# A change to a kernel

A Trainium2 kernel in Tile. Each change is traced through the code before it is run; then its result is given, and at the end why.

## The inputs

From the reference program:

~~~python
D_MODEL = 1024
BATCH = 1
SEQ = 512
DEPTH = 1
D_RNN = 1536
RNN_BLOCKS = 12
RNN_BLOCK = D_RNN // RNN_BLOCKS
RG_C = 8.0
CONV_K = 4
DN_HEADS = 8
DN_DK = 128
DN_DV = 128
DN_QK = DN_HEADS * DN_DK
DN_V = DN_HEADS * DN_DV
DN_QKV = 2 * DN_QK + DN_V
CHUNK = 64
D_FF = ((8 * D_MODEL + 3 * 256 - 1) // (3 * 256)) * 256
EPS = 1e-6
N_BA = 4 * DN_HEADS
N_GATES = 2 * D_MODEL
SPLIT_IDX = [D_RNN, 2 * D_RNN, 2 * D_RNN + DN_QKV, 2 * D_RNN + DN_QKV + DN_V,
             2 * D_RNN + DN_QKV + DN_V + N_BA]
N_IN = 2 * D_RNN + DN_QKV + DN_V + N_BA + N_GATES
kernel_name = "hybrid_rglru_gdn_parallel_encoder"
_drawn_inputs = setup_inputs
def setup_inputs(seed: int = 0) -> dict:
    key = jax.random.key(seed)
    ks = jax.random.split(key, 24)
    f32 = jnp.float32
    nrm = lambda k, shape, s: jax.random.normal(k, shape, f32) * s
    lam_u = jax.random.uniform(ks[9], (DEPTH, 2, D_RNN), f32, 0.9, 0.999) ** (1.0 / RG_C)
    dt = jnp.exp(jax.random.uniform(ks[14], (DEPTH, 2, DN_HEADS), f32, math.log(1e-3), math.log(1e-1)))
    return {
        "x": jax.random.normal(ks[0], (BATCH, SEQ, D_MODEL), f32),
        "mix_norm": 1.0 + nrm(ks[1], (DEPTH, D_MODEL), 0.02),
        "w_in": nrm(ks[2], (DEPTH, D_MODEL, N_IN), D_MODEL ** -0.5),
        "rg_conv_w": nrm(ks[3], (DEPTH, CONV_K, D_RNN), CONV_K ** -0.5),
        "rg_conv_b": nrm(ks[4], (DEPTH, D_RNN), 0.01),
        "rg_wa": nrm(ks[5], (DEPTH, 2, RNN_BLOCKS, RNN_BLOCK, RNN_BLOCK), RNN_BLOCK ** -0.5),
        "rg_ba": nrm(ks[6], (DEPTH, 2, D_RNN), 0.01),
        "rg_wx": nrm(ks[7], (DEPTH, 2, RNN_BLOCKS, RNN_BLOCK, RNN_BLOCK), RNN_BLOCK ** -0.5),
        "rg_bx": nrm(ks[8], (DEPTH, 2, D_RNN), 0.01),
        "rg_lambda": jnp.log(lam_u) - jnp.log1p(-lam_u),
        "w_rnn_proj": nrm(ks[10], (DEPTH, D_RNN, D_MODEL), D_RNN ** -0.5),
        "dn_conv_w": nrm(ks[11], (DEPTH, CONV_K, DN_QKV), CONV_K ** -0.5),
        "dn_a_log": jnp.log(jax.random.uniform(ks[12], (DEPTH, 2, DN_HEADS), f32, 1.0, 16.0)),
        "dn_dt_bias": jnp.log(jnp.expm1(dt)),
        "dn_norm": 1.0 + nrm(ks[13], (DEPTH, DN_DV), 0.02),
        "w_dn_proj": nrm(ks[15], (DEPTH, DN_V, D_MODEL), DN_V ** -0.5),
        "w_out": nrm(ks[16], (DEPTH, D_MODEL, D_MODEL), D_MODEL ** -0.5),
        "ffn_norm": 1.0 + nrm(ks[17], (DEPTH, D_MODEL), 0.02),
        "w_gate_up": nrm(ks[18], (DEPTH, D_MODEL, 2 * D_FF), D_MODEL ** -0.5),
        "w_down": nrm(ks[19], (DEPTH, D_FF, D_MODEL), D_FF ** -0.5),
        "final_norm": 1.0 + nrm(ks[20], (D_MODEL,), 0.02),
    }
def setup_inputs(seed=0):
    import zlib
    import numpy as np
    out = dict(_drawn_inputs(seed))
    spreads = {}
    factors = {'mix_norm': 3.827,
     'rg_ba': 64.0,
     'rg_bx': 59.869,
     'dn_norm': 8.0,
     'ffn_norm': 13.302,
     'final_norm': 8.762,
     'rg_conv_b': 5.351}
    for name, (base, spread) in spreads.items():
        noise = np.random.default_rng([zlib.crc32(name.encode()), seed]).standard_normal(out[name].shape)
        drawn = base * np.exp(spread * noise) if base else spread * noise
        out[name] = __import__('jax').numpy.asarray(drawn.astype(out[name].dtype))
    for name, factor in factors.items():
        out[name] = (out[name] * factor).astype(out[name].dtype)
    return out
~~~

## The kernel

This version passes the check below. Parts that the changes do not touch are left out, as marked.

~~~python
from contextlib import ExitStack
import concourse.bass as bass
import concourse.tile as tile
from concourse import mybir
from concourse._compat import with_exitstack
F32 = mybir.dt.float32
F32R = mybir.dt.float32r
BF16 = mybir.dt.bfloat16
AF = mybir.ActivationFunctionType
ALU = mybir.AluOpType
PSUM = bass.MemoryType.PSUM
DRAM = bass.MemoryType.DRAM
P = 128
D = 1024
S = 512
NT = S // P
KD = D // P
D_RNN = 1536
NB = D_RNN // P
H = 8
DQK = H * P
C_RX, C_RY, C_Q, C_K, C_V, C_Z = 0, 1536, 3072, 4096, 5120, 6144
C_BA, C_G = 7168, 7200
D_FF = 2816
NF = D_FF // P
EPS = 1e-6
@with_exitstack
def trunk(ctx: ExitStack, tc: tile.TileContext, x, mix_norm, w_in, rg_conv_w, rg_conv_b, rg_wa, rg_ba, rg_wx, rg_bx,
          rg_lambda, w_rnn_proj, dn_conv_w, dn_a_log, dn_dt_bias, dn_norm, w_dn_proj, w_out, ffn_norm, w_gate_up,
          w_down, final_norm, out):
    nc = tc.nc
    V, A, G, T = nc.vector, nc.scalar, nc.gpsimd, nc.tensor
    DQ = nc.gpsimd
    cp = ctx.enter_context(tc.tile_pool(name="cp", bufs=1))
    wp = ctx.enter_context(tc.tile_pool(name="wp", bufs=2))
    t2 = ctx.enter_context(tc.tile_pool(name="t2", bufs=12))
    t4 = ctx.enter_context(tc.tile_pool(name="t4", bufs=20))
    dn = ctx.enter_context(tc.tile_pool(name="dn", bufs=1))
    hp = ctx.enter_context(tc.tile_pool(name="hp", bufs=1))
    sp = ctx.enter_context(tc.tile_pool(name="sp", bufs=2))
    dp = ctx.enter_context(tc.tile_pool(name="dp", bufs=2, space=DRAM))
    ps = ctx.enter_context(tc.tile_pool(name="ps", bufs=3, space=PSUM))
    uid = [0]
    def nm(s):
        uid[0] += 1
        return f"{s}{uid[0]}"
    def bank(tag, bufs):
        return ps.tile([P, 512], F32, tag=tag, name=nm(tag), bufs=bufs)
    def mmb():
        return bank("mm", 3)
    def axb():
        return bank("ax", 3)
    def stb():
        return bank("st", 2)
    def two(dt=F32, shape=(P, 512)):
        return t2.tile(list(shape), dt, tag="t2", name=nm("t2_"))
    def four(dt=F32, shape=(P, 2, 512)):
        return t4.tile(list(shape), dt, tag="t4", name=nm("t4_"))
    def small(shape, tag, bufs=2, dt=F32):
        return sp.tile(list(shape), dt, tag=tag, name=nm(tag), bufs=bufs)
    def const(shape, tag, dt=F32):
        return cp.tile(list(shape), dt, tag=tag, name=tag)
    last_table = [None]
    def act(out_, in_, func, **kw):
        if last_table[0] is None:
            i = A.activation(out_, in_, func, **kw)
        else:
            with tc.issue_after(last_table[0]):
                i = A.activation(out_, in_, func, **kw)
        last_table[0] = i.ins
        return i
    def f(ap):
        return ap.bitcast(F32)
    ident = const([P, P], "ident")
    identb = const([P, P], "identb", BF16)
    upi, loi, su, sl = (const([P, P], n) for n in ("upi", "loi", "su", "sl"))
    ones = const([P, P], "ones")
    slr, sur = const([P, P], "slr", F32R), const([P, P], "sur", F32R)
    nmf, nmb = const([P, P], "nmf", BF16), const([P, P], "nmb", BF16)
    eps_t = const([P, 1], "eps_t")
    G.memset(ones, 1.0)
    G.memset(eps_t, EPS)
    for t, pat, cm, op in ((upi, 1, -1, ALU.is_ge), (su, 1, -1, ALU.is_gt), (loi, -1, 1, ALU.is_ge), (sl, -1, 1, ALU.is_gt)):
        G.affine_select(out=t, in_=ones, pattern=[[pat, P]], compare_op=op, fill=0.0, base=0, channel_multiplier=cm)
    V.tensor_tensor(ident, upi, loi, ALU.mult)
    V.tensor_copy(identb, ident)
    V.tensor_copy(slr, sl)
    V.tensor_copy(sur, su)
    V.tensor_scalar(nmf, sl, -1000.0, None, ALU.mult)
    V.tensor_scalar(nmb, su, -1000.0, None, ALU.mult)
    def load_gain(src):
        g = cp.tile([P, D], F32, tag="gain", name=nm("gain"))
        A.dma_start(g, src.partition_broadcast(P))
        return g
    def rms_rstd(src, tag):
        ssq = small([P, 1], "ssq", 4)
        junk = four(shape=(P, D))
        A.activation(junk, src, AF.Square, accum_out=ssq)
        rst = small([P, 1], "rst", 4)
        act(rst, ssq, AF.Sqrt, scale=1.0 / D, bias=eps_t)
        rin = small([P, 1], "rin", 4)
        V.reciprocal(rin, rst)
        return rin
    xs = []
    for c in range(NT):
        xc = four(shape=(P, D))
        A.dma_start(xc, x[0, c * P:(c + 1) * P, :])
        xs.append(xc)
    gain = load_gain(mix_norm[0])
    def norm_transpose(src, gain_, hh, hl, c):
        rin = rms_rstd(src, f"n{c}")
        xn = four(shape=(P, D))
        V.scalar_tensor_tensor(xn, src, rin, gain_, ALU.mult, ALU.mult)
        for g2 in range(2):
            pt = axb()
            for j in range(4):
                kt = 4 * g2 + j
                T.transpose(pt[:, j * P:(j + 1) * P], xn[:, kt * P:(kt + 1) * P], ident)
            pv = pt.rearrange("p (k t) -> p k t", k=4)
            ho = hh[:, 4 * g2:4 * g2 + 4, c * P:(c + 1) * P]
            A.copy(ho, pv)
            V.tensor_tensor(hl[:, 4 * g2:4 * g2 + 4, c * P:(c + 1) * P], pv, f(ho), ALU.subtract)
    hh = hp.tile([P, KD, S], F32R, tag="hh", name="hh1")
    hl = hp.tile([P, KD, S], F32R, tag="hl", name="hl1")
    for c in range(NT):
        norm_transpose(xs[c], gain, hh, hl, c)
    prow = two(shape=(P, 2, P))
    G.memset(prow, 0.0)
    par = const([P, 2, P], "par")
    rows = [(rg_conv_w[0], "k (b p) -> (k b) p", 48), (rg_conv_b, "o (b p) -> (o b) p", 12),
            (rg_ba[0], "d (b p) -> (d b) p", 24), (rg_bx[0], "d (b p) -> (d b) p", 24), (dn_norm, "o (b p) -> (o b) p", 1)]
    r0 = 0
    off = []
    for src, pat, n in rows:
        G.dma_start(prow[r0:r0 + n, 0, :], src.rearrange(pat, p=P))
        off.append(r0)
        r0 += n
    G.dma_start(prow[0:96, 1, :], dn_conv_w[0].rearrange("k (b p) -> (k b) p", p=P))
# ... lines 139 to 143 left out
    O_CW, O_CB, O_BA, O_BX, O_DN = off
    def pcol(i, j):
        return par[:, i, j:j + 1]
    rg_w = lambda k, b: pcol(0, O_CW + 12 * k + b)
    rg_b = lambda b: pcol(0, O_CB + b)
    dn_w = lambda k, b: pcol(1, 24 * k + b)
    zero_t = const([P, 1], "zero_t")
    G.memset(zero_t, 0.0)
    def softplus(dst, src, shape, tag):
        ab = small(shape, tag + "a", 1)
        A.activation(ab, src, AF.Abs)
        e = small(shape, tag + "e", 1)
        act(e, ab, AF.Exp, scale=-1.0)
        w = small(shape, tag + "w", 1)
        V.tensor_scalar(w, e, 1.0, None, ALU.add)
        ln = small(shape, tag + "l", 1)
        act(ln, w, AF.Ln)
        wm = small(shape, tag + "m", 1)
        V.tensor_scalar(wm, w, -1.0, None, ALU.add)
        V.tensor_tensor(wm, e, wm, ALU.subtract)
        V.reciprocal(w, w)
        V.tensor_tensor(wm, wm, w, ALU.mult)
        V.tensor_tensor(ln, ln, wm, ALU.add)
        V.scalar_tensor_tensor(dst, src, 0.0, ln, ALU.max, ALU.add)
    win = w_in[0].rearrange("(k p) n -> p k n", p=P)
    def weights(src, kk, m=P):
        raw = wp.tile([P, 8, P], F32, tag="wraw", name=nm("wraw"), bufs=3)
        hi = wp.tile([P, 8, P], F32R, tag="whi", name=nm("whi"))
        lo = wp.tile([P, 8, P], F32R, tag="wlo", name=nm("wlo"))
        nc.sync.dma_start(raw[:, :kk, :m], src)
        A.copy(hi[:, :kk, :m], raw[:, :kk, :m])
        V.tensor_tensor(lo[:, :kk, :m], raw[:, :kk, :m], f(hi[:, :kk, :m]), ALU.subtract)
        return hi, lo
    def mm3(po, hi, lo, xh, xl, kk, first, last, m=P):
        for k in range(kk):
            T.matmul(po, hi[:, k, :m], xh(k), start=first and k == 0, stop=False)
            T.matmul(po, hi[:, k, :m], xl(k), start=False, stop=False)
        for k in range(kk):
            T.matmul(po, lo[:, k, :m], xh(k), start=False, stop=last and k == kk - 1)
    def in_proj(col, m=P):
        hi, lo = weights(win[:, :, col:col + m], KD, m)
        po = mmb()
        mm3(po[:m, :], hi, lo, lambda k: hh[:, k, :], lambda k: hl[:, k, :], KD, True, True, m)
        return po
    def split(src, pair):
        A.copy(pair[:, 0, :], src)
        V.tensor_tensor(pair[:, 1, :], src, f(pair[:, 0, :]), ALU.subtract)
    def conv(po, w, bias):
        u = two()
        A.activation(u, po, AF.Identity, scale=w(2), bias=bias)
        V.scalar_tensor_tensor(u[:, 2:S], po[:, 0:S - 2], w(0), u[:, 2:S], ALU.mult, ALU.add)
        V.scalar_tensor_tensor(u[:, 1:S], po[:, 0:S - 1], w(1), u[:, 1:S], ALU.mult, ALU.add)
        V.scalar_tensor_tensor(u[:, 0:S - 1], po[:, 1:S], w(3), u[:, 0:S - 1], ALU.mult, ALU.add)
        return u
    dtb = const([P, 16], "dtb")
    alog = const([P, 16], "alog")
# ... lines 200 to 220 left out
    V.tensor_copy(cat[:, 64:88], lam)
    softplus(spt, cat, [P, 88], "sp")
    ea = const([P, 16], "ea")
    act(ea, alog, AF.Exp)
    gt = const([P, 64], "gt")
    V.scalar_tensor_tensor(gt.rearrange("p (a c) -> p a c", c=NT), spt[:, 0:64].rearrange("p (a c) -> p a c", c=NT), -1.0,
                           ea.unsqueeze(2).to_broadcast([P, 16, NT]), ALU.mult, ALU.mult)
    rgs = const([P, 24], "rgs")
    V.tensor_scalar(rgs, spt[:, 64:88], -8.0, None, ALU.mult)
    rgt = const([P, 24], "rgt")
    V.tensor_scalar(rgt, rgs, -0.5, None, ALU.mult)
    gh, gl = const([P, 64], "gh", F32R), const([P, 64], "gl", F32R)
    V.tensor_copy(gh, gt)
    V.tensor_tensor(gl, gt, f(gh), ALU.subtract)
    pg = axb()
    for d, (m1, m2) in enumerate(((upi, sl), (loi, su))):
        T.matmul(pg[:, 32 * d:32 * d + 32], m1, gt[:, 32 * d:32 * d + 32], start=True, stop=True)
        T.matmul(pg[:, 64 + 32 * d:96 + 32 * d], m2, gt[:, 32 * d:32 * d + 32], start=True, stop=True)
    T.matmul(pg[:, 128:192], ones, gt, start=True, stop=True)
    ge = const([P, 3, 64], "ge")
    act(ge.rearrange("p a b -> p (a b)"), pg[:, 0:192], AF.Exp)
    egc, elast, egl = ge[:, 0, :], ge[:, 1, :], ge[:, 2, :]
    negc = const([P, 64], "negc")
    V.tensor_scalar(negc, egc, -1.0, None, ALU.mult)
    wa = rg_wa[0].rearrange("d n k j -> k n d j")
    wx = rg_wx[0].rearrange("d n k j -> k n d j")
    yr = [None] * NB
    def rg_front(b):
        raw = wp.tile([P, 4, P], F32, tag="graw", name=nm("graw"), bufs=1)
        nc.sync.dma_start(raw[:, 0:2, :], wa[:, b])
        nc.sync.dma_start(raw[:, 2:4, :], wx[:, b])
        ghi = wp.tile([P, 4, P], F32R, tag="ghi", name=nm("ghi"), bufs=1)
        glo = wp.tile([P, 4, P], F32R, tag="glo", name=nm("glo"), bufs=1)
        A.copy(ghi, raw)
        V.tensor_tensor(glo, raw, f(ghi), ALU.subtract)
        po = in_proj(C_RX + b * P)
        u = conv(po, lambda k: rg_w(k, b), rg_b(b))
        us = four(F32R)
        split(u, us)
        r, i = four(), four()
        for q in range(4):
            d = q % 2
            pq = axb()
            T.matmul(pq, ghi[:, q, :], us[:, 0, :], start=True, stop=False)
            T.matmul(pq, ghi[:, q, :], us[:, 1, :], start=False, stop=False)
            T.matmul(pq, glo[:, q, :], us[:, 0, :], start=False, stop=True)
            dst = (r if q < 2 else i)[:, d, :]
            act(dst, pq, AF.Sigmoid, bias=pcol(0, (O_BA if q < 2 else O_BX) + 12 * d + b))
        V.tensor_tensor(i, i, u.unsqueeze(1).to_broadcast([P, 2, S]), ALU.mult)
        return r, i
    def rg_exp(b, r):
        a, th = four(), four()
        for d in range(2):
            act(a[:, d, :], r[:, d, :], AF.Exp, scale=rgs[:, 12 * d + b:12 * d + b + 1])
        for d in range(2):
            act(th[:, d, :], r[:, d, :], AF.Tanh, scale=rgt[:, 12 * d + b:12 * d + b + 1])
        return a, th
    def rg_rest(b, iu, a, th):
        act(th, th, AF.Sqrt)
        V.scalar_tensor_tensor(th, a, 1.0, th, ALU.add, ALU.mult)
        V.tensor_tensor(th, th, iu, ALU.mult)
        hs = four()
        V.tensor_tensor_scan(hs[:, 0, :], a[:, 0, :], th[:, 0, :], 0.0, ALU.mult, ALU.add)
        V.tensor_tensor_scan(hs[:, 1, ::-1], a[:, 1, ::-1], th[:, 1, ::-1], 0.0, ALU.mult, ALU.add)
        V.tensor_tensor(hs[:, 0, :], hs[:, 0, :], hs[:, 1, :], ALU.add)
        return hs
    def rg_out(b, hs):
        po = in_proj(C_RY + b * P)
        gy = two()
        act(gy, po, AF.Gelu_apprx_tanh)
        V.tensor_tensor(gy, hs[:, 0, :], gy, ALU.mult)
        y = four(F32R)
        split(gy, y)
        yr[b] = y
    def rg_group(bs):
        fr = [rg_front(b) for b in bs]
        ex = [rg_exp(b, r) for b, (r, i) in zip(bs, fr)]
        hs = [rg_rest(b, i, a, th) for b, (r, i), (a, th) in zip(bs, fr, ex)]
        for b, h_ in zip(bs, hs):
            rg_out(b, h_)
    mix = [None] * KD
    def gate_tile(col):
        po = in_proj(col)
        g = two()
        act(g, po, AF.Sigmoid)
        return g
    def k_proj(wv, n, kts, acts):
        po = mmb()
        done = 0
        while done < kts:
            kk = min(8 if kts == 8 else 6, kts - done)
            hi, lo = weights(wv[:, done:done + kk, n * P:(n + 1) * P], kk)
            mm3(po, hi, lo, lambda k: acts[done + k][:, 0, :], lambda k: acts[done + k][:, 1, :], kk, done == 0, done + kk == kts)
            done += kk
        return po
# ... lines 316 to 318 left out
    def dn_front(g):
# ... lines 320 to 347 left out
        act(rt, ssq, AF.Sqrt, bias=eps_t)
# ... lines 349 to 355 left out
        for hi_, h in enumerate(hs_):
# ... lines 357 to 360 left out
            V.tensor_tensor(vn[h].rearrange("p (c d) -> p c d", c=NT), pt.rearrange("p (c d) -> p c d", c=NT),
                            rt[:, 0, hi_, :].unsqueeze(2).to_broadcast([P, NT, P]), ALU.mult)
    sg, kd, na, yinv = {}, {}, {}, {}
    def dn_mats(g):
        hs_ = (2 * g, 2 * g + 1)
# ... lines 366 to 372 left out
        for d in range(2):
            for h in hs_:
                c0 = 32 * d + 4 * h
                rh, rl = two(F32R), two(F32R)
                mk = (upi if d == 0 else loi).unsqueeze(1).to_broadcast([P, NT, P])
                for r_, g_ in ((rh, gh), (rl, gl)):
                    V.tensor_tensor(r_.rearrange("p (c i) -> p c i", c=NT), mk, f(g_[:, c0:c0 + 4]).unsqueeze(2).to_broadcast([P, NT, P]), ALU.mult)
                pd = axb()
                lt = slr if d == 0 else sur
                T.matmul(pd, lt, rh, start=True, stop=False)
                T.matmul(pd, lt, rl, start=False, stop=False)
                T.matmul(pd.rearrange("p (c i) -> p c i", c=NT), identb, (nmf if d == 0 else nmb).unsqueeze(1).to_broadcast([P, NT, P]),
                         start=False, stop=True)
                dt_ = two()
                act(dt_, pd, AF.Exp)
                dts[d, h] = dt_
        na[g] = dn.tile([P, 2, 2, 8, P], F32, tag="na", name=nm("na"))
        for hi_, h in enumerate(hs_):
            for cc in range(2):
                pk = axb()
                for c2 in range(2):
                    c = 2 * cc + c2
                    T.matmul(pk[:, c2 * 256:(c2 + 1) * 256].rearrange("p (a i) -> p a i", a=2), kq[h][:, 0, c * P:(c + 1) * P],
                             kq[h][:, :, c * P:(c + 1) * P], start=True, stop=True)
                for c2 in range(2):
                    c = 2 * cc + c2
                    for d in range(2):
                        V.scalar_tensor_tensor(na[g][:, :, d, 4 * hi_ + c, :], pk[:, c2 * 256:(c2 + 1) * 256].rearrange("p (a i) -> p a i", a=2),
                                               s_[:, d, 4 * hi_ + c:4 * hi_ + c + 1],
                                               dts[d, h][:, c * P:(c + 1) * P].unsqueeze(1).to_broadcast([P, 2, P]), ALU.mult, ALU.mult)
        for hi_, h in enumerate(hs_):
            kd[h] = four(shape=(P, 2, NT, P))
            for d in range(2):
                for c in range(NT):
                    G.tensor_scalar(kd[h][:, d, c, :], ktok[h][:, c * P:(c + 1) * P], sE[:, d, 4 * hi_ + c:4 * hi_ + c + 1], 1.0, ALU.mult, ALU.mult)
    def dn_inverse(g):
        hs_ = (2 * g, 2 * g + 1)
        sn = dp.tile([4, 2, 8, 32, 32], F32, tag="sn", name=nm("sn"))
        Y = [na[g][:, 0, d] for d in range(2)]
        for b in range(4):
            DQ.dma_start(sn[b].rearrange("d p r c -> r d p c"), na[g][32 * b:32 * b + 32, 0, :, :, 32 * b:32 * b + 32])
        B = four(shape=(P, 32, 32))
        B2 = four(shape=(P, 32, 32))
        for b in range(4):
            DQ.dma_start(B[8 * b:8 * b + 8], sn[b, 0])
            DQ.dma_start(B2[32 + 8 * b:40 + 8 * b], sn[b, 1])
        V.tensor_copy(B[32:64], B2[32:64].rearrange("p r c -> p c r"))
        X = four(shape=(P, 32, 32))
        V.tensor_scalar(X[0:64], B[0:64], -1.0, None, ALU.mult)
        tmp = two(shape=(P, 256))
        for l in range(30, 0, -1):
            n = 31 - l
            tv = tmp[0:64, 0:l * n].rearrange("p (j c) -> p j c", j=l)
            V.tensor_tensor(tv, B[0:64, 0:l, l:l + 1].to_broadcast([64, l, n]), X[0:64, l, l + 1:32].unsqueeze(1).to_broadcast([64, l, n]), ALU.mult)
            V.tensor_tensor(X[0:64, 0:l, l + 1:32], X[0:64, 0:l, l + 1:32], tv, ALU.subtract)
        V.memset(X.rearrange("p r c -> p (r c)")[0:64, 0:1024:33], 1.0)
        XT = B2
        V.tensor_copy(XT[0:64], X[0:64].rearrange("p r c -> p c r"))
        sy = dp.tile([2, 4, 2, 8, 32, 32], F32, tag="sy", name=nm("sy"))
        for d in range(2):
            for z in range(2):
                src = X if z == d else XT
                for b in range(4):
                    DQ.dma_start(sy[z, b, d], src[32 * d + 8 * b:32 * d + 8 * b + 8])
        Z = four(shape=(P, 2, 8, 64))
        G.memset(Z, 0.0)
        for b in range(4):
            DQ.dma_start(na[g][32 * b:32 * b + 32, 0, :, :, 32 * b:32 * b + 32], sy[0, b].rearrange("d p r c -> r d p c"))
            o = 32 * (b % 2)
            DQ.dma_start(Z[32 * b:32 * b + 32, :, :, o:o + 32], sy[1, b].rearrange("d p r c -> r d p c"))
        pr = axb()
        for hi_, h in enumerate(hs_):
            for c in range(NT):
                p8 = 4 * hi_ + c
                for b0 in (0, 2):
                    b1 = b0 + 1
                    for d, (i0, i1) in enumerate(((b0, b1), (b1, b0))):
                        T.matmul(pr[32 * i1:32 * i1 + 32, 32 * p8:32 * p8 + 32], Y[d][32 * i0:32 * i0 + 32, p8, 32 * i1:32 * i1 + 32],
                                 Z[32 * i0:32 * i0 + 32, d, p8, 32 * (i0 % 2):32 * (i0 % 2) + 32], start=True, stop=True,
                                 tile_position=(32 * i0, 32 * i1))
        R = two(shape=(P, 512))
# ... lines 454 to 477 left out
        A.activation(R2, pr2, AF.Copy, scale=-1.0)
# ... lines 479 to 486 left out
    def dn_state(g):
        hs_ = (2 * g, 2 * g + 1)
        Y = yinv[g]
        chains = [(d, hi_) for d in range(2) for hi_ in range(2)]
        st = two()
# ... lines 492 to 573 left out
        act(so, so, AF.Sqrt, scale=1.0 / P, bias=eps_t)
# ... lines 575 to 591 left out
    def rnn_side(n):
        po = in_proj(C_G + n * P)
        g = two()
        act(g, po, AF.Sigmoid)
        po2 = k_proj(wr, n, NB, yr)
        V.tensor_tensor(mixs[n // 2][:, n % 2, :], po2, g, ALU.mult)
    def dn_gate(n):
        po = in_proj(C_G + D + n * P)
        act(gds[n // 2][:, n % 2, :], po, AF.Sigmoid)
    dn_front(0)
    for g in range(4):
# ... lines 603 to 608 left out
        if g == 0:
            for n in range(KD):
                rnn_side(n)
        else:
            for n in range(3 * g - 3, min(3 * g, KD)):
                dn_gate(n)
    mh = []
    for n in range(KD):
        po = k_proj(wd, n, KD, ydn)
        m_ = mixs[n // 2][:, n % 2, :]
        t_ = two()
        V.tensor_tensor(t_, po, gds[n // 2][:, n % 2, :], ALU.mult)
        V.tensor_tensor(t_, t_, m_, ALU.add)
        y = four(F32R)
        split(t_, y)
        mh.append(y)
    x1 = []
    for c in range(NT):
        xc = four(shape=(P, D))
        A.dma_start(xc, x[0, c * P:(c + 1) * P, :])
        x1.append(xc)
    gain2 = load_gain(ffn_norm[0])
    def weights_w(src):
        raw = wp.tile([P, 2, 512], F32, tag="wraw", name=nm("wraw"), bufs=3)
        nc.sync.dma_start(raw, src)
        hi = four(F32R)
        lo = four(F32R)
        A.copy(hi, raw)
        V.tensor_tensor(lo, raw, f(hi), ALU.subtract)
        return hi, lo
    wo = w_out[0].rearrange("(k p) n -> p k n", p=P)
    hh2 = hp.tile([P, KD, S], F32R, tag="hh", name="hh2")
    hl2 = hp.tile([P, KD, S], F32R, tag="hl", name="hl2")
    for half in range(2):
        ws = [weights_w(wo[:, 2 * k2:2 * k2 + 2, half * 512:(half + 1) * 512]) for k2 in range(4)]
        for c in range(NT):
            po = mmb()
            cs_ = slice(c * P, (c + 1) * P)
            for k in range(KD):
                hi, lo = ws[k // 2]
                T.matmul(po, mh[k][:, 0, cs_], hi[:, k % 2, :], start=k == 0, stop=False)
                T.matmul(po, mh[k][:, 0, cs_], lo[:, k % 2, :], start=False, stop=False)
                T.matmul(po, mh[k][:, 1, cs_], hi[:, k % 2, :], start=False, stop=k == KD - 1)
            xv = x1[c][:, half * 512:(half + 1) * 512]
            V.tensor_tensor(xv, po, xv, ALU.add)
            if half:
                norm_transpose(x1[c], gain2, hh2, hl2, c)
    wg = w_gate_up[0].rearrange("(k p) n -> p k n", p=P)
    fa = []
    for n in range(NF):
        pos = []
        for c0 in (n * P, D_FF + n * P):
            hi, lo = weights(wg[:, :, c0:c0 + P], KD)
            po = mmb()
            mm3(po, hi, lo, lambda k: hh2[:, k, :], lambda k: hl2[:, k, :], KD, True, True)
            pos.append(po)
        s_ = two()
        act(s_, pos[0], AF.Silu)
        V.tensor_tensor(s_, s_, pos[1], ALU.mult)
        y = four(F32R)
        split(s_, y)
        fa.append(y)
    gain3 = load_gain(final_norm)
    wdn = w_down[0].rearrange("(k p) n -> p k n", p=P)
    banks = [[(mmb, mmb, mmb, axb, axb, axb, stb, stb)[2 * c + hf]() for hf in range(2)] for c in range(NT)]
    for k in range(NF):
        raw = wp.tile([P, 1024], F32, tag="wraw", name=nm("wraw"), bufs=3)
        nc.sync.dma_start(raw, wdn[:, k, :])
        hi = wp.tile([P, 1024], F32R, tag="whi", name=nm("whi"))
        lo = wp.tile([P, 1024], F32R, tag="wlo", name=nm("wlo"))
        A.copy(hi, raw)
        V.tensor_tensor(lo, raw, f(hi), ALU.subtract)
        for c in range(NT):
            cs_ = slice(c * P, (c + 1) * P)
            for hf in range(2):
                hs_ = slice(hf * 512, (hf + 1) * 512)
                T.matmul(banks[c][hf], fa[k][:, 0, cs_], hi[:, hs_], start=k == 0, stop=False)
                T.matmul(banks[c][hf], fa[k][:, 0, cs_], lo[:, hs_], start=False, stop=False)
                T.matmul(banks[c][hf], fa[k][:, 1, cs_], hi[:, hs_], start=False, stop=k == NF - 1)
    for c in range(NT):
        for hf in range(2):
            xv = x1[c][:, hf * 512:(hf + 1) * 512]
            V.tensor_tensor(xv, banks[c][hf], xv, ALU.add)
        rin = rms_rstd(x1[c], f"f{c}")
        V.scalar_tensor_tensor(x1[c], x1[c], rin, gain3, ALU.mult, ALU.mult)
        nc.sync.dma_start(out[0, c * P:(c + 1) * P, :], x1[c])
_INS = ["x", "mix_norm", "w_in", "rg_conv_w", "rg_conv_b", "rg_wa", "rg_ba", "rg_wx", "rg_bx", "rg_lambda", "w_rnn_proj",
        "dn_conv_w", "dn_a_log", "dn_dt_bias", "dn_norm", "w_dn_proj", "w_out", "ffn_norm", "w_gate_up", "w_down", "final_norm"]
_OUTS = [((1, 512, 1024), "float32")]
def kernel(**inputs):
    import numpy as _np
    import concourse.bacc as _bacc
    import concourse.tile as _tile
    from concourse import mybir as _mybir
    from concourse.bass_utils import run_bass_kernel_spmd as _run
    nc = _bacc.Bacc("TRN2", target_bir_lowering=False, num_devices=1)
    arrays, args = {}, []
    for name in _INS:
        a = _np.ascontiguousarray(inputs[name])
        arrays[f"in_{name}_dram"] = a
        args.append(nc.dram_tensor(f"in_{name}_dram", a.shape, _mybir.dt.from_np(a.dtype), kind="ExternalInput").ap())
    for i, (shape, dtype) in enumerate(_OUTS):
        dt = _mybir.dt.from_np(_np.dtype(dtype))
        args.append(nc.dram_tensor(f"out_{i}_dram", shape, dt, kind="ExternalOutput").ap())
    with _tile.TileContext(nc) as tc:
        trunk(tc, *args)
    r = _run(nc, [arrays], core_ids=[0])
    got = tuple(r.results[0][f"out_{i}_dram"] for i in range(len(_OUTS)))
    return got[0]
~~~

## The check

Each version is built for the chip and then run in the instruction-level simulator with its race detector on. The run must end, and the outputs must be finite and agree with the reference within bounds. A version can fail by a data race, a semaphore race, a deadlock, NaN or inf, wrong values, a read of memory that it has not written, or a refusal by the build. The simulator fills memory that was never written with NaN and refuses most reads of bytes that still belong to an earlier tile. Tile gives a tile its slot at its first write; tiles of one tag take their slots in the order in which the code first writes them, while other ready work may be reordered; a deadlock over slots is found when the kernel is built.

## Change 1, to the kernel above

~~~diff
--- before.py
+++ after.py
@@ -24,17 +24,267 @@
 D_FF = 2816
 NF = D_FF // P
 EPS = 1e-6
+SWITCH = 12.0
+N2, N4 = 12, 20
+class Plan:
+    TABLES = {AF.Exp: ("exp", "lnexp"), AF.Tanh: ("exp", "sigmoid", "silu", "gelu"), AF.Sigmoid: ("sigmoid",), AF.Sqrt: ("sqrt",),
+              AF.Ln: ("lnexp",), AF.Silu: ("silu",), AF.Gelu_apprx_tanh: ("gelu",)}
+    def __init__(self, nc):
+        self.nc = nc
+        self.ops = []
+        self.t = 0.0
+        self.tags = {}
+        self.tile_tag = {}
+        self.hist = {}
+        self.keep = set()
+    def tile(self, pool, shape, dt, tag, bufs, name):
+        ap = pool.tile(list(shape), dt, tag=tag, name=name, bufs=bufs)
+        self.tile_tag[ap.tensor.name] = tag
+        self.tags[tag] = bufs
+        return ap
+    @staticmethod
+    def region(ap):
+        t = ap.tensor
+        name = t.name
+        dims = list(ap.ap)
+        if ap.space == PSUM:
+            return name, 0, P, 1
+        if ap.space == DRAM:
+            lo = hi = ap.offset
+            for s, n in dims:
+                lo, hi = (lo, hi + s * (n - 1)) if s >= 0 else (lo + s * (n - 1), hi)
+            return name, lo, hi + 1, 1
+        pitch = 1
+        for n in t.shape[1:]:
+            pitch *= n
+        p0, off = divmod(ap.offset, pitch)
+        free = [(s, n) for s, n in dims[1:] if s != 0 and n > 1]
+        free.sort(key=lambda d: abs(d[0]))
+        starts, run = [off], 1
+        for s, n in free:
+            if s < 0:
+                starts, s = [x + s * (n - 1) for x in starts], -s
+            if s <= run:
+                run = s * (n - 1) + run
+            else:
+                starts = [x + s * i for x in starts for i in range(n)]
+        gran = max(1, pitch // 256)
+        mask = 0
+        for x in starts:
+            a, b = x // gran, (x + run - 1) // gran
+            mask |= ((1 << (b - a + 1)) - 1) << a
+        return name, p0, p0 + dims[0][1], mask
+    def add(self, eng, fn, outs, ins, cost, tail=0.0, table=None):
+        i = len(self.ops)
+        deps = set()
+        touched = set()
+        for aps, write in ((ins, False), (outs, True)):
+            for ap in aps:
+                name, p0, p1, mask = self.region(ap)
+                if name not in self.tile_tag and name not in self.keep:
+                    continue
+                touched.add(name)
+                h = self.hist.setdefault(name, [])
+                for j, q0, q1, m, w in h:
+                    if (write or w) and j != i and q0 < p1 and p0 < q1 and m & mask:
+                        deps.add(j)
+        for aps, write in ((ins, False), (outs, True)):
+            for ap in aps:
+                name, p0, p1, mask = self.region(ap)
+                if name not in self.tile_tag and name not in self.keep:
+                    continue
+                h = self.hist[name]
+                if write:
+                    h[:] = [r for r in h if not (p0 <= r[1] and r[2] <= p1 and r[3] | mask == mask) or r[0] == i]
+                h.append((i, p0, p1, mask, write))
+        self.ops.append((eng, fn, deps, touched, cost, tail, table, self.t))
+    def order(self):
+        import heapq
+        ops = self.ops
+        n = len(ops)
+        left = [len(o[2]) for o in ops]
+        users = [[] for _ in range(n)]
+        for i, o in enumerate(ops):
+            for d in o[2]:
+                users[d].append(i)
+        uses, first = {}, {}
+        for i, o in enumerate(ops):
+            for name in o[3]:
+                if name in self.tile_tag:
+                    uses[name] = uses.get(name, 0) + 1
+                    first[name] = min(first.get(name, (1e18, 0)), (o[7], i))
+        free = dict(self.tags)
+        queue = {tag: [] for tag in self.tags}
+        for name, key in first.items():
+            queue[self.tile_tag[name]].append((key, name))
+        for q in queue.values():
+            q.sort()
+        held = set()
+        ready = {e: [] for e in ("PE", "DVE", "ACT", "POOL", "SP")}
+        busy = dict.fromkeys(ready, False)
+        events = []
+        bus = [0.0]
+        table = [None]
+        result = []
+        start = {}
+        def slots(i):
+            need = [name for name in ops[i][3] if name in self.tile_tag and name not in held]
+            for name in need:
+                tag = self.tile_tag[name]
+                ahead = 0
+                for key, other in queue[tag]:
+                    if other == name:
+                        break
+                    ahead += 1
+                    if ahead >= free[tag]:
+                        return None
+                if free[tag] <= ahead:
+                    return None
+            return need
+        def pick(e, now):
+            best = None
+            for key in ready[e]:
+                k, i = key
+                o = ops[i]
+                if e == "ACT" and o[6] is not None and table[0] not in o[6]:
+                    k += SWITCH
+                if best is not None and (k, i) >= best[0]:
+                    continue
+                if slots(i) is None:
+                    continue
+                best = ((k, i), key)
+            return best and best[1]
+        def launch(e, now):
+            key = pick(e, now)
+            if key is None:
+                return
+            ready[e].remove(key)
+            i = key[1]
+            o = ops[i]
+            for name in slots(i):
+                tag = self.tile_tag[name]
+                free[tag] -= 1
+                held.add(name)
+                queue[tag].remove((first[name], name))
+            c = o[4]
+            if e == "ACT" and o[6] is not None and table[0] not in o[6]:
+                table[0] = o[6][0]
+                c += 1283
+            done = now + c
+            busy[e] = True
+            start[i] = now
+            result.append(i)
+            heapq.heappush(events, (done, 0, i, e))
+            if o[5]:
+                end = max(bus[0], done + 1000) + o[5]
+                bus[0] = end
+                heapq.heappush(events, (end + 900, 1, i, e))
+            else:
+                heapq.heappush(events, (done, 1, i, e))
+        for i in range(n):
+            if not left[i]:
+                heapq.heappush(ready[ops[i][0]], (ops[i][7], i))
+        now = 0.0
+        while True:
+            for e in ready:
+                if not busy[e]:
+                    launch(e, now)
+            if not events:
+                break
+            now = events[0][0]
+            while events and events[0][0] <= now:
+                _, kind, i, e = heapq.heappop(events)
+                if kind == 0:
+                    busy[e] = False
+                elif kind == 2:
+                    ready[e].append((ops[i][7], i))
+                else:
+                    for name in ops[i][3]:
+                        if name in self.tile_tag:
+                            uses[name] -= 1
+                            if not uses[name]:
+                                held.discard(name)
+                                free[self.tile_tag[name]] += 1
+                    for u in users[i]:
+                        left[u] -= 1
+                        if not left[u]:
+                            ue = ops[u][0]
+                            if ue == ops[i][0]:
+                                ready[ue].append((ops[u][7], u))
+                            else:
+                                heapq.heappush(events, (now + 70, 2, u, ue))
+        if len(result) < n:
+            stuck = [i for i in range(n) if i not in start and not left[i]]
+            raise RuntimeError(f"{len(result)} of {n}: stuck {[(ops[i][0], ops[i][7], [(x, self.tile_tag.get(x)) for x in ops[i][3]]) for i in stuck[:6]]} free {free}")
+        self.now = now
+        self.start = start
+        return result
+def elems(ap):
+    n = 1
+    for s, m in list(ap.ap)[1:]:
+        n *= m
+    return n
+class Rec:
+    def __init__(self, plan, eng, real):
+        self.plan, self.eng, self.real = plan, eng, real
+    def __getattr__(self, op):
+        real = getattr(self.real, op)
+        def call(*a, **kw):
+            args = list(a) + list(kw.values())
+            aps = [x for x in args if hasattr(x, "ap") and hasattr(x, "tensor")]
+            out = kw.get("out", a[0] if a else None)
+            outs = [out] + ([kw["accum_out"]] if kw.get("accum_out") is not None else [])
+            ins = [x for x in aps if not any(x is o for o in outs)]
+            big = [x for x in ins if elems(x) > 1 or x.space == PSUM]
+            n = max([elems(out)] + [elems(x) for x in ins])
+            psum = any(x.space == PSUM for x in aps)
+            ptr = sum(1 for x in ins if elems(x) == 1) if n > 1 else 0
+            table, tail = None, 0.0
+            e = self.eng
+            if op == "dma_start":
+                tail = max(out.nbytes(), 1) / 330.0
+                cost = 650 if e == "SP" else 1000 if e == "POOL" else 60
+                if min(list(out.ap)[-1][1], list(a[1].ap)[-1][1]) < 128:
+                    tail *= 2
+            elif e == "PE":
+                rhs = a[2] if op == "matmul" else a[1]
+                n = elems(out)
+                four_ = rhs.dtype == F32
+                cols = elems(a[1]) if op == "matmul" else P
+                if four_:
+                    cost = max(n, 128 if cols > 64 else 64 if cols > 32 else 32) * 4 / 2.4
+                else:
+                    cost = max(n / 2.4, 107 if rhs.dtype == F32R else 54)
+            elif e == "ACT":
+                cost = (51 if psum else 93) + 0.834 * n + 93 * ptr + (93 if len(outs) > 1 else 0)
+                if op == "activation":
+                    table = Plan.TABLES.get(a[2])
+            elif e == "DVE":
+                if op == "reciprocal":
+                    cost = 69 + 6.25 * n
+                elif op in ("tensor_tensor", "tensor_tensor_scan"):
+                    cost = 69 + 1.042 * n
+                elif op == "scalar_tensor_tensor":
+                    cost = 130 + 1.042 * n
+                else:
+                    cost = 68 + (1.042 if psum else 0.521) * n + 61 * ptr
+            else:
+                cost = {"tensor_tensor": 150 + 2.1 * n, "memset": 35 + 0.834 * n}.get(op, 240 + 0.84 * n)
+            self.plan.add(e, lambda: real(*a, **kw), outs, ins, cost, tail, table)
+        return call
 @with_exitstack
 def trunk(ctx: ExitStack, tc: tile.TileContext, x, mix_norm, w_in, rg_conv_w, rg_conv_b, rg_wa, rg_ba, rg_wx, rg_bx,
           rg_lambda, w_rnn_proj, dn_conv_w, dn_a_log, dn_dt_bias, dn_norm, w_dn_proj, w_out, ffn_norm, w_gate_up,
           w_down, final_norm, out):
     nc = tc.nc
-    V, A, G, T = nc.vector, nc.scalar, nc.gpsimd, nc.tensor
-    DQ = nc.gpsimd
+    plan = Plan(nc)
+    V, A, G, T = Rec(plan, "DVE", nc.vector), Rec(plan, "ACT", nc.scalar), Rec(plan, "POOL", nc.gpsimd), Rec(plan, "PE", nc.tensor)
+    Q = Rec(plan, "SP", nc.sync)
+    DQ = G
     cp = ctx.enter_context(tc.tile_pool(name="cp", bufs=1))
     wp = ctx.enter_context(tc.tile_pool(name="wp", bufs=2))
-    t2 = ctx.enter_context(tc.tile_pool(name="t2", bufs=12))
-    t4 = ctx.enter_context(tc.tile_pool(name="t4", bufs=20))
+    t2 = ctx.enter_context(tc.tile_pool(name="t2", bufs=N2))
+    t4 = ctx.enter_context(tc.tile_pool(name="t4", bufs=N4))
     dn = ctx.enter_context(tc.tile_pool(name="dn", bufs=1))
     hp = ctx.enter_context(tc.tile_pool(name="hp", bufs=1))
     sp = ctx.enter_context(tc.tile_pool(name="sp", bufs=2))
@@ -44,31 +294,27 @@
     def nm(s):
         uid[0] += 1
         return f"{s}{uid[0]}"
-    def bank(tag, bufs):
-        return ps.tile([P, 512], F32, tag=tag, name=nm(tag), bufs=bufs)
+    def new(pool, shape, tag, bufs, dt=F32):
+        return plan.tile(pool, shape, dt, tag, bufs, nm(tag))
     def mmb():
-        return bank("mm", 3)
+        return new(ps, (P, 512), "mm", 3)
     def axb():
-        return bank("ax", 3)
+        return new(ps, (P, 512), "ax", 3)
     def stb():
-        return bank("st", 2)
+        return new(ps, (P, 512), "st", 2)
     def two(dt=F32, shape=(P, 512)):
-        return t2.tile(list(shape), dt, tag="t2", name=nm("t2_"))
+        return new(t2, shape, "t2", N2, dt)
     def four(dt=F32, shape=(P, 2, 512)):
-        return t4.tile(list(shape), dt, tag="t4", name=nm("t4_"))
+        return new(t4, shape, "t4", N4, dt)
     def small(shape, tag, bufs=2, dt=F32):
-        return sp.tile(list(shape), dt, tag=tag, name=nm(tag), bufs=bufs)
+        return new(sp, shape, tag, bufs, dt)
     def const(shape, tag, dt=F32):
-        return cp.tile(list(shape), dt, tag=tag, name=tag)
-    last_table = [None]
+        return new(cp, shape, tag, 1, dt)
     def act(out_, in_, func, **kw):
-        if last_table[0] is None:
-            i = A.activation(out_, in_, func, **kw)
-        else:
-            with tc.issue_after(last_table[0]):
-                i = A.activation(out_, in_, func, **kw)
-        last_table[0] = i.ins
-        return i
+        A.activation(out_, in_, func, **kw)
+        return len(plan.ops) - 1
+    def at(t):
+        plan.t = t
     def f(ap):
         return ap.bitcast(F32)
     ident = const([P, P], "ident")
@@ -89,7 +335,7 @@
     V.tensor_scalar(nmf, sl, -1000.0, None, ALU.mult)
     V.tensor_scalar(nmb, su, -1000.0, None, ALU.mult)
     def load_gain(src):
-        g = cp.tile([P, D], F32, tag="gain", name=nm("gain"))
+        g = new(cp, (P, D), "gain", 1)
         A.dma_start(g, src.partition_broadcast(P))
         return g
     def rms_rstd(src, tag):
@@ -167,10 +413,10 @@
         V.scalar_tensor_tensor(dst, src, 0.0, ln, ALU.max, ALU.add)
     win = w_in[0].rearrange("(k p) n -> p k n", p=P)
     def weights(src, kk, m=P):
-        raw = wp.tile([P, 8, P], F32, tag="wraw", name=nm("wraw"), bufs=3)
-        hi = wp.tile([P, 8, P], F32R, tag="whi", name=nm("whi"))
-        lo = wp.tile([P, 8, P], F32R, tag="wlo", name=nm("wlo"))
-        nc.sync.dma_start(raw[:, :kk, :m], src)
+        raw = new(wp, (P, 8, P), "wraw", 3, F32)
+        hi = new(wp, (P, 8, P), "whi", 2, F32R)
+        lo = new(wp, (P, 8, P), "wlo", 2, F32R)
+        Q.dma_start(raw[:, :kk, :m], src)
         A.copy(hi[:, :kk, :m], raw[:, :kk, :m])
         V.tensor_tensor(lo[:, :kk, :m], raw[:, :kk, :m], f(hi[:, :kk, :m]), ALU.subtract)
         return hi, lo
@@ -246,11 +492,11 @@
     wx = rg_wx[0].rearrange("d n k j -> k n d j")
     yr = [None] * NB
     def rg_front(b):
-        raw = wp.tile([P, 4, P], F32, tag="graw", name=nm("graw"), bufs=1)
-        nc.sync.dma_start(raw[:, 0:2, :], wa[:, b])
-        nc.sync.dma_start(raw[:, 2:4, :], wx[:, b])
-        ghi = wp.tile([P, 4, P], F32R, tag="ghi", name=nm("ghi"), bufs=1)
-        glo = wp.tile([P, 4, P], F32R, tag="glo", name=nm("glo"), bufs=1)
+        raw = new(wp, (P, 4, P), "graw", 1, F32)
+        Q.dma_start(raw[:, 0:2, :], wa[:, b])
+        Q.dma_start(raw[:, 2:4, :], wx[:, b])
+        ghi = new(wp, (P, 4, P), "ghi", 1, F32R)
+        glo = new(wp, (P, 4, P), "glo", 1, F32R)
         A.copy(ghi, raw)
         V.tensor_tensor(glo, raw, f(ghi), ALU.subtract)
         po = in_proj(C_RX + b * P)
@@ -386,7 +632,7 @@
                 dt_ = two()
                 act(dt_, pd, AF.Exp)
                 dts[d, h] = dt_
-        na[g] = dn.tile([P, 2, 2, 8, P], F32, tag="na", name=nm("na"))
+        na[g] = new(dn, (P, 2, 2, 8, P), "na", 1)
         for hi_, h in enumerate(hs_):
             for cc in range(2):
                 pk = axb()
@@ -407,7 +653,7 @@
                     G.tensor_scalar(kd[h][:, d, c, :], ktok[h][:, c * P:(c + 1) * P], sE[:, d, 4 * hi_ + c:4 * hi_ + c + 1], 1.0, ALU.mult, ALU.mult)
     def dn_inverse(g):
         hs_ = (2 * g, 2 * g + 1)
-        sn = dp.tile([4, 2, 8, 32, 32], F32, tag="sn", name=nm("sn"))
+        sn = new(dp, (4, 2, 8, 32, 32), "sn", 2)
         Y = [na[g][:, 0, d] for d in range(2)]
         for b in range(4):
             DQ.dma_start(sn[b].rearrange("d p r c -> r d p c"), na[g][32 * b:32 * b + 32, 0, :, :, 32 * b:32 * b + 32])
@@ -428,7 +674,7 @@
         V.memset(X.rearrange("p r c -> p (r c)")[0:64, 0:1024:33], 1.0)
         XT = B2
         V.tensor_copy(XT[0:64], X[0:64].rearrange("p r c -> p c r"))
-        sy = dp.tile([2, 4, 2, 8, 32, 32], F32, tag="sy", name=nm("sy"))
+        sy = new(dp, (2, 4, 2, 8, 32, 32), "sy", 2)
         for d in range(2):
             for z in range(2):
                 src = X if z == d else XT
@@ -629,8 +875,8 @@
         x1.append(xc)
     gain2 = load_gain(ffn_norm[0])
     def weights_w(src):
-        raw = wp.tile([P, 2, 512], F32, tag="wraw", name=nm("wraw"), bufs=3)
-        nc.sync.dma_start(raw, src)
+        raw = new(wp, (P, 2, 512), "wraw", 3, F32)
+        Q.dma_start(raw, src)
         hi = four(F32R)
         lo = four(F32R)
         A.copy(hi, raw)
@@ -672,10 +918,10 @@
     wdn = w_down[0].rearrange("(k p) n -> p k n", p=P)
     banks = [[(mmb, mmb, mmb, axb, axb, axb, stb, stb)[2 * c + hf]() for hf in range(2)] for c in range(NT)]
     for k in range(NF):
-        raw = wp.tile([P, 1024], F32, tag="wraw", name=nm("wraw"), bufs=3)
-        nc.sync.dma_start(raw, wdn[:, k, :])
-        hi = wp.tile([P, 1024], F32R, tag="whi", name=nm("whi"))
-        lo = wp.tile([P, 1024], F32R, tag="wlo", name=nm("wlo"))
+        raw = new(wp, (P, 1024), "wraw", 3, F32)
+        Q.dma_start(raw, wdn[:, k, :])
+        hi = new(wp, (P, 1024), "whi", 2, F32R)
+        lo = new(wp, (P, 1024), "wlo", 2, F32R)
         A.copy(hi, raw)
         V.tensor_tensor(lo, raw, f(hi), ALU.subtract)
         for c in range(NT):
@@ -691,7 +937,10 @@
             V.tensor_tensor(xv, banks[c][hf], xv, ALU.add)
         rin = rms_rstd(x1[c], f"f{c}")
         V.scalar_tensor_tensor(x1[c], x1[c], rin, gain3, ALU.mult, ALU.mult)
-        nc.sync.dma_start(out[0, c * P:(c + 1) * P, :], x1[c])
+        Q.dma_start(out[0, c * P:(c + 1) * P, :], x1[c])
+    with tc.manual_schedule():
+        for i in plan.order():
+            plan.ops[i][1]()
 _INS = ["x", "mix_norm", "w_in", "rg_conv_w", "rg_conv_b", "rg_wa", "rg_ba", "rg_wx", "rg_bx", "rg_lambda", "w_rnn_proj",
         "dn_conv_w", "dn_a_log", "dn_dt_bias", "dn_norm", "w_dn_proj", "w_out", "ffn_norm", "w_gate_up", "w_down", "final_norm"]
 _OUTS = [((1, 512, 1024), "float32")]
~~~

### Trace

1. The diff, hunk by hunk.
 - Header: adds `SWITCH`, `N2, N4 = 12, 20`, `Plan` (dependency recorder and list scheduler), `elems` and `Rec` (engine proxy).
 - `trunk` start: V, A, G, T and a new `Q` become proxies; pools t2/t4 keep 12 and 20 buffers.
 - Allocators: `mmb`, `axb`, `stb`, `two`, `four`, `small`, `const` go through `new` and `plan.tile`. `act` loses `issue_after`. `at` is added.
 - `load_gain`, `weights`, `rg_front`, `na`, `sn`, `sy`, `weights_w`, down-projection weights: tiles through `new`, loads through `Q`.
 - End: output store on `Q`; the recorded calls are replayed in `plan.order()` inside `tc.manual_schedule()`.

2. Sizes. PSUM tags stay mm 3, ax 3, st 2: 8 banks of 2 KiB, the 16 KiB of a partition. t2 and t4 keep their counts, wraw keeps 3, whi/wlo 2, graw/ghi/glo 1. `cp` has bufs=1, so "gain" keeps 1. No pool grows; no space fault.

3. Recording. Does a lambda capture a changed variable? `lambda: real(*a, **kw)` closes over the arguments of that call, and `real` is local to one `__getattr__` call. Each op keeps its own operands. `matmul` passes the moving operand as `a[2]`, and `transpose` passes its input as `a[1]`, which is what the cost code reads. Closed.

4. The removed `issue_after` ordered table-using activations for table locality. Does a value depend on it? Data does not pass through that edge, and the Trainium skill says the compiler back end puts a table load before every activation that needs one. Only time is affected.

5. Dependencies in `add`. The test is `if name not in self.tile_tag and name not in self.keep: continue`. `tile_tag` is filled only in `plan.tile`. `keep` starts as `set()`, and no hunk adds to it. Any tile made by a direct `pool.tile` call is therefore invisible: no read-after-write, write-after-read or slot count.

6. Which tiles are still direct? The unchanged lines `hh = hp.tile([P, KD, S], F32R, tag="hh", name="hh1")` and `hl = hp.tile(..., name="hl1")`, and later `hh2`, `hl2`, are in no hunk. Their names enter neither set. Some lines of dn_front, dn_mats, dn_inverse, dn_state and dn_out are left out; nothing is taken from them.

7. Writers of `hh`: in `norm_transpose`, `A.copy(ho, pv)`, and for `hl` the subtraction by V. Readers: `in_proj`, `mm3(po[:m, :], hi, lo, lambda k: hh[:, k, :], lambda k: hl[:, k, :], ...)`. For a matmul `T.matmul(po, hi[:, k, :m], xh(k), ...)`, `add` records deps on `hi` and on `po`; the access to `hh1` is skipped. The subtraction's read of `f(ho)` also gets no edge to the copy that writes it.

8. Does the scheduler's priority restore the order? `at` is never called in a printed line, so keys are `(0.0, i)`: program order only among ops already ready. An op whose recorded deps are done runs whenever its engine is idle. The time of each side has to be worked out.

9. Writer side. The four x loads are launched on ACT at 0, 60, 120, 180 and the gain load at 240. Each moves 128*1024*4 = 524288 bytes, tail 524288/330 = about 1589 ns on the one modelled `bus`. Five such tails from about 1060 give at least 9000 ns, plus 900 for completion: gain arrives near 10 µs, later with weights interleaved. `V.scalar_tensor_tensor(xn, src, rin, gain_, ...)` needs the gain, then come fp32 transposes, then the copy. The first write of `hh` is modelled after about 11 µs, and chunk c=3 well after that.

10. Reader side. SP has only weight loads ahead of it. The first full `wraw` load launches within the first microseconds, as `wraw` has three free slots, and shares the bus with x. The copy to `hi` takes 93 + 0.834*1024, about 950 ns, on an ACT that has gaps while x and gain travel; the subtraction to `lo` takes about 1140 ns. The first matmuls need only `hi` and an mm bank (three free), so PE likely has them ready before the gain is in. PE has no transpose ready at that time, since no `xn` exists.

11. Could the slot queue hold the matmul back? `slots(i)` checks tags whi and mm; the first tile in each queue has nothing ahead. It does not look at hh. Even if the first projection were delayed to chunk c=0, each matmul reads `hh[:, k, :]`, all 512 columns, while columns 384:512 are written only after the fourth chunk's norm. Nothing recorded makes PE wait for that.

12. What does the replay produce? `for i in plan.order(): plan.ops[i][1]()` emits in that order under `manual_schedule`. The projection matmul is traced before the `A.copy(ho, pv)` that fills its operand. Tile derives edges from the traced order, so it can see only a read followed by a write: it may order the write after the read, but cannot make the read wait for a later write. The bytes of `hh1` at that read were never written.

13. Same fault later: `hh2` has tag "hh" in the one-buffer `hp`. Its FFN matmuls lack an edge to the second `norm_transpose`, so they too may come first. If `hh2` were written before `hh1`'s last reader was traced, the single slot could be mishandled as well. The first of the two comes after the first fault.

14. Tracked tiles otherwise: DRAM tiles sn and sy use `new`, regions use offset ranges with overlap, and PSUM is taken as the whole tile, which is conservative. A covering write drops old records only after depending on them. Nothing further found there.

15. Weighing. The `hh`/`hl` omission is met at the first input projection and follows from the printed cost model. The forecast is a read of never-written SBUF. A refusal at build because the tile has no slot when first read, or NaN surfacing from that read, are the alternatives.

Verdict before the run: it reads memory that it has not written, or goes out of bounds (chance of passing: 5 in 100).

### Result

The version read memory that it had not written, or went out of bounds.

~~~text
RuntimeError: Attempt to read data for sbuf tensor hh1_98 (id: 23) accessed memory that's uninitialized
~~~

## Trying a fix

Steps 5 to 7 found it: `hh1_98` in the message is the `hh1` tile of step 6, skipped by the guard in `add`. All four `hp` tiles need slots through `new`, because `hh2` reuses `hh1`'s slot; the guard itself must stop dropping on-chip accesses silently.

~~~diff
--- before.py
+++ after.py
@@ -82,5 +82,5 @@
             for ap in aps:
                 name, p0, p1, mask = self.region(ap)
-                if name not in self.tile_tag and name not in self.keep:
+                if ap.space == DRAM and name not in self.tile_tag and name not in self.keep:
                     continue
                 touched.add(name)
@@ -92,5 +92,5 @@
             for ap in aps:
                 name, p0, p1, mask = self.region(ap)
-                if name not in self.tile_tag and name not in self.keep:
+                if ap.space == DRAM and name not in self.tile_tag and name not in self.keep:
                     continue
                 h = self.hist[name]
@@ -367,6 +367,6 @@
             A.copy(ho, pv)
             V.tensor_tensor(hl[:, 4 * g2:4 * g2 + 4, c * P:(c + 1) * P], pv, f(ho), ALU.subtract)
-    hh = hp.tile([P, KD, S], F32R, tag="hh", name="hh1")
-    hl = hp.tile([P, KD, S], F32R, tag="hl", name="hl1")
+    hh = new(hp, (P, KD, S), "hh", 1, F32R)
+    hl = new(hp, (P, KD, S), "hl", 1, F32R)
     for c in range(NT):
         norm_transpose(xs[c], gain, hh, hl, c)
@@ -884,6 +884,6 @@
         return hi, lo
     wo = w_out[0].rearrange("(k p) n -> p k n", p=P)
-    hh2 = hp.tile([P, KD, S], F32R, tag="hh", name="hh2")
-    hl2 = hp.tile([P, KD, S], F32R, tag="hl", name="hl2")
+    hh2 = new(hp, (P, KD, S), "hh", 1, F32R)
+    hl2 = new(hp, (P, KD, S), "hl", 1, F32R)
     for half in range(2):
         ws = [weights_w(wo[:, 2 * k2:2 * k2 + 2, half * 512:(half + 1) * 512]) for k2 in range(4)]
~~~

Each projection matmul now depends on the copies and subtractions that fill its columns, and `hh2` and `hl2` wait until the first pair has no user left. Every new edge points backwards in recorded order, and earlier tiles keep their slots reserved, so the planner should not stick. The pool sizes stay the same. The remaining risk is a directly allocated rotating tile in left-out lines, which would have edges but no slot count, or a fault hidden behind this read. Chance of passing: 80 in 100.

The patched version passed the check.

The run confirms the fault is cured; the patched version was not run on a chip. The cause's "must" is too strong: with the four tiles in `tile_tag`, the old guard would have recorded their accesses too. The two guard hunks were not tested alone and concern tiles still allocated directly, of which no printed line has one; the forecast's remaining risk is a guess at left-out lines. No part of the change is given up.

## Why change 1 failed

The rule comes from the change's code: an on-chip access gets a dependency and a counted slot if its tile went through `plan.tile`, which fills `tile_tag`; `keep` stays empty in the printed lines. Before the change the same `hp.tile` lines were harmless, because calls were traced in program order and Tile itself tracked the tiles. A chip, not run, would be harmed: the replayed order reads bytes that nothing has yet filled.

The trace in hindsight. The forecast was right. Step 5 decided it, with step 6 naming the direct tiles and step 12 the replay order.

Step 1 is false on two points: the load in `load_gain` stays on `A`, as step 9 has it, and the transfers of `sn` and `sy` stay on `DQ`.

Step 8 is false in two details. An operation whose dependencies are done also needs its slots, which step 11 takes up. And on ACT, `pick` adds `SWITCH` to the key of an activation whose table is not loaded, so ready ACT operations do not simply go in program order. The outcome rests on neither: step 11 finds the slots free, and `A.copy` has no table.

Step 7's subtraction is a second possible first reader: after the transposes, `launch` visits DVE before ACT. The trace noted its missing edge but did not follow it.

The result shows that a read of `hh1` before its write was caught; the message does not say which instruction made it. Step 15's alternatives, refusal and NaN, fall away. Step 13's `hh2` fault was not seen by itself; the patched version closes it along with the first. Step 10's early weight timing rests partly on unseen operations.

To carry over. When a change replaces traced order with its own recorded dependencies, list every tile allocation and check that the accesses to each tile are recorded, and that its slot is counted where tiles share one. In change 1 a tile that skipped the registering call lost both silently.
